# A change to a kernel

A Trainium2 kernel in Tile. Each change is traced through the code before it is run; then its result is given, and at the end why.

## The inputs

From the reference program:

~~~python
D_MODEL = 1024
BATCH = 1
SEQ = 512
DEPTH = 1
DEC_BATCH = 8
DEC_SEQ = 8
PAST_LEN = 2048
PAGE_SIZE = 128
D_FF = 2816
D_SSM = 2 * D_MODEL
SSD_HEAD_DIM = 64
SSD_HEADS = D_SSM // SSD_HEAD_DIM
SSD_GROUPS = 4
D_STATE = 128
D_CONV = 4
CONV_DIM = D_SSM + 2 * SSD_GROUPS * D_STATE
SSD_CHUNK = 128
ATT_HEAD_DIM = 64
ATT_HEADS = D_MODEL // ATT_HEAD_DIM
KV_HEADS = 4
Q_PER_KV = ATT_HEADS // KV_HEADS
ATT_DIM = ATT_HEADS * ATT_HEAD_DIM
KV_DIM = KV_HEADS * ATT_HEAD_DIM
Q_BLOCK = 128
IN_DIM = D_SSM + CONV_DIM + SSD_HEADS + ATT_DIM + 2 * KV_DIM + ATT_HEADS + 2 * D_MODEL
RMS_EPS = 1e-6
kernel_name = 'hybrid_ssd_fox_macaron_step'
~~~

The reference program's inputs, by name, type and shape:

~~~text
x_prompt: float32 [1, 512, 1024]
x_sample: float32 [8, 8, 1024]
cache_k: float32 [1, 160, 128, 4, 64]
cache_v: float32 [1, 160, 128, 4, 64]
cache_logf: float32 [1, 160, 128, 16]
state_ssm: float32 [1, 8, 32, 64, 128]
state_conv: float32 [1, 8, 3, 3072]
page_table: int32 [8, 16]
ffn1_norm: float32 [1, 1024]
ffn1_w_gate: float32 [1, 1024, 2816]
ffn1_w_up: float32 [1, 1024, 2816]
ffn1_w_down: float32 [1, 2816, 1024]
mix_norm: float32 [1, 1024]
w_in: float32 [1, 1024, 8752]
conv_w: float32 [1, 4, 3072]
conv_b: float32 [1, 3072]
dt_bias: float32 [1, 32]
a_log: float32 [1, 32]
d_skip: float32 [1, 32]
ssd_norm: float32 [1, 2048]
q_norm: float32 [1, 64]
k_norm: float32 [1, 64]
b_f: float32 [1, 16]
w_ssd_proj: float32 [1, 2048, 1024]
w_attn_proj: float32 [1, 1024, 1024]
w_out: float32 [1, 1024, 1024]
ffn2_norm: float32 [1, 1024]
ffn2_w_gate: float32 [1, 1024, 2816]
ffn2_w_up: float32 [1, 1024, 2816]
ffn2_w_down: float32 [1, 2816, 1024]
~~~

## The kernel

This version passes the check below. Parts that the changes do not touch are left out, as marked.

~~~python
from contextlib import ExitStack
import numpy as np
import concourse.bass as bass
import concourse.tile as tile
from concourse import mybir
F32 = mybir.dt.float32
F32R = mybir.dt.float32r
I32 = mybir.dt.int32
AF = mybir.ActivationFunctionType
ALU = mybir.AluOpType
AX = mybir.AxisListType
PSUM = bass.MemoryType.PSUM
DRAM = bass.MemoryType.DRAM
P = 128
OFFSET = 3000
D = 1024
NP = 512
NS = 64
NT = NP + NS
HT = NT // 2
B = 8
T = 8
DFF = 2816
NF = DFF // P
DSSM = 2048
CONV = 3072
NPG = 16
NPOOL = 160
EPS = 1e-6
BIG = 1e30
CZ, CX, CB, CC, CDT = 0, 2048, 4096, 4608, 5120
CQ, CK, CV, CF, CGS, CGA = 5152, 6176, 6432, 6688, 6704, 7728
_o = 0
COFF = {}
for _n, _w in (("id", P), ("one", P), ("cm", P), ("mT", P), ("smT", NS), ("sgn", 1),
               ("ev", 1), ("od", 1), ("kb", 4), ("hE", 38), ("scan", NT), ("sm", B * NS), ("rq", 4), ("page", P)):
    COFF[_n] = (_o, _w)
    _o += _w
NCONST = _o
def constants():
    c = np.zeros((P, NCONST), np.float32)
    def put(n, a):
        o, w = COFF[n]
        c[: a.shape[0], o:o + w] = a
# ... lines 45 to 61 left out
    put("scan", np.concatenate([np.tile(row_a, (32, 1)), np.tile(row_c, (16, 1))]) * 1.0)
    tr = i % T
# ... lines 64 to 67 left out
    return c
def ap3(ap, offset, dims):
    return bass.AP(tensor=ap.tensor, offset=ap.offset + offset, ap=[list(d) for d in dims])
def build(ctx, tc, A, O):
    nc = tc.nc
    uid = [0]
    def tl(pool, shape, dt=F32, tag=None, bufs=None):
        uid[0] += 1
        kw = {} if bufs is None else {"bufs": bufs}
        return pool.tile(shape, dt, tag=tag, name=f"{tag}_{uid[0]}", **kw)
    def pool(name, bufs=1, **kw):
        return tc.tile_pool(name=name, bufs=bufs, **kw)
    mm = nc.tensor.matmul
    act = nc.scalar.activation
    V = nc.vector
    G = nc.gpsimd
    constp = ctx.enter_context(pool("const"))
    wp = ctx.enter_context(pool("w"))
    xp = ctx.enter_context(pool("x", bufs=8))
    tp = ctx.enter_context(pool("tmp", bufs=2))
    accp = ctx.enter_context(pool("acc", bufs=2, space=PSUM))
# ... lines 89 to 92 left out
    ident = tl(constp, [P, P], tag="ident")
    nc.scalar.dma_start(out=ident, in_=A["consts"][:, :P])
    def C(n, rows=P):
        o, w = COFF[n]
        return cst[:rows, o - P:o - P + w]
    def bank(tag, bufs=None):
        return tl(sp, [P, 512], tag=tag, bufs=bufs)
    def tr():
        return bank("tr", 2)
    def sm():
        return bank("mm", 2)
    def pv():
        return bank("pv", 2)
    wide = [True, 0]
    def acc():
        wide[1] += 1
        if wide[0] and wide[1] % 2:
            return pv()[:, :HT]
        return tl(accp, [P, 512], tag="acc")[:, :HT]
    def soon():
        return tc.high_priority(offset=OFFSET)
    def hs(half):
        return slice(half * HT, (half + 1) * HT)
    def stage(src, k0, nk, c0, ncol, q=nc.sync):
        st = tl(wp, [P, nk, ncol], tag="stage", bufs=4)
        q.dma_start(out=st, in_=src[k0 * P:(k0 + nk) * P, c0:c0 + ncol].rearrange("(k p) c -> p k c", p=P))
        return st
    turn = [0]
    share = [0]
    def split(view, nk, m=P):
        hi = tl(wp, [P, nk, m], F32R, tag="whi", bufs=4)
        lo = tl(wp, [P, nk, m], F32R, tag="wlo", bufs=4)
        turn[0] += 1
        e = G if share[0] and turn[0] % share[0] == 0 else V
        with soon():
            act(hi, view, AF.Copy)
            e.tensor_tensor(lo, view, hi.bitcast(F32), ALU.subtract)
        return hi, lo
    class Cols:
        def __init__(self, src, c0, k0=0, nk=8, width=256):
            self.src, self.c0, self.k0, self.nk, self.width = src, c0, k0, nk, width
            self.at = None
        def load(self, j, queues=(nc.sync, nc.sync, nc.sync)):
            per = self.width // P
            if self.at != j // per:
                self.at = j // per
                self.st = []
                for k in range(0, self.nk, 4):
                    n = min(4, self.nk - k)
                    self.st.append((n, stage(self.src, self.k0 + k, n, self.c0 + self.at * self.width, self.width, queues[k // 4])))
            return self
        def get(self, j):
            per = self.width // P
            self.load(j)
            o = (j % per) * P
            w = []
            for n, st in self.st:
                hi, lo = split(st[:, :, o:o + P], n)
                w += [(hi[:, i, :], lo[:, i, :]) for i in range(n)]
            return w
    def mm3(out, w, xs, half, first=True, last=True):
        n = len(w)
        for i, ((hi, lo), (xh, xl)) in enumerate(zip(w, xs)):
            a, b = xh[:, hs(half)], xl[:, hs(half)]
            mm(out, lhsT=hi, rhs=a, start=first and i == 0, stop=False)
            mm(out, lhsT=hi, rhs=b, start=False, stop=False)
            mm(out, lhsT=lo, rhs=a, start=False, stop=last and i == n - 1)
    def hilo(hp, view, tagh, tagl, scale=None, n=NT, bufs=None):
        hi = tl(hp, [P, n], F32R, tag=tagh, bufs=bufs)
        lo = tl(hp, [P, n], F32R, tag=tagl, bufs=bufs)
        if scale is None:
            act(hi, view, AF.Copy)
            V.tensor_tensor(lo, view, hi.bitcast(F32), ALU.subtract)
        else:
            act(hi, view, AF.Copy, scale=scale)
            V.scalar_tensor_tensor(lo, view, scale, hi.bitcast(F32), ALU.mult, ALU.subtract)
        return hi, lo
# ... lines 170 to 177 left out
        for _ in range(3):
# ... lines 179 to 182 left out
    def spread(y, base, r):
        t = tr()
        for c in range(4):
            mm(t[:, c * P:(c + 1) * P], lhsT=y[:, c:c + 1].to_broadcast([P, P]), rhs=ident, start=True, stop=True)
        act(r[:, :NP], t, AF.Copy)
        t = sm()
        if base:
            mm(t[:, :NS], lhsT=y[:, 4:5].to_broadcast([P, P]), rhs=ident[:, NS:], start=True, stop=True)
        else:
            mm(t[:, :NS], lhsT=y[:NS, 4:5].to_broadcast([NS, P]), rhs=ident[:NS, :NS], start=True, stop=True)
        act(r[:, NP:], t[:, :NS], AF.Copy)
        return r
    def rowscale(s, inv, r):
        with soon():
            t = tr()
            mm(t, lhsT=C("one"), rhs=s[:, :NP], start=True, stop=True)
            t2 = sm()
            mm(t2[:, :NS], lhsT=C("one"), rhs=s[:, NP:], start=True, stop=True)
            V.transpose(r[:, :NP], t)
            V.transpose(r[:, NP:], t2[:, :NS])
            x = tl(tp, [P, NT // 32], tag="rsx", bufs=1)
            V.tensor_scalar(x, r.rearrange("p (b t) -> p b t", t=32)[:, :, 0], inv, EPS, ALU.mult, ALU.add)
            y = rsqrt(x, NT // 32)
            V.transpose(r, y.unsqueeze(2).to_broadcast([P, NT // 32, 32]))
            return r
    class Norm:
        def __init__(self, wcol, sqp=None):
            self.wcol, self.xs, self.n, self.sqp = wcol, [], 0, sqp
        def add(self, h, squares=True):
            k = self.n
            self.xs.append(hilo(xp, h, "xh", "xl", scale=P1[:, self.wcol + k:self.wcol + k + 1]))
            self.n += 1
            if not squares:
                return
            if k == 0:
                self.s = tl(self.sqp, [P, NT], tag="ssq", bufs=1)
                act(self.s, h, AF.Square)
            else:
                q = tl(tp, [P, NT], tag="sq", bufs=1)
                act(q, h, AF.Square)
                G.tensor_tensor(self.s, self.s, q, ALU.add)
        def finish(self):
            self.r = rowscale(self.s, 1.0 / D, tl(tp, [P, NT], tag="rbc", bufs=1))
    def silu_half(out, hv, rp):
        n = hv.shape[-1]
        for o0 in range(0, n, HT):
            th = tl(rp, [P, HT], tag="th", bufs=2)
            act(th, hv[:, o0:o0 + HT], AF.Tanh)
            V.scalar_tensor_tensor(out[:, o0:o0 + HT], th, 1.0, hv[:, o0:o0 + HT], ALU.add, ALU.mult)
    hD = tl(dram, [P, 8, NT], tag="hD")
    scD = tl(dram, [P, 24, 24], tag="scD")
# ... lines 234 to 237 left out
    mattD = tl(dram, [P, 8, NT], tag="mattD")
    thD = tl(dram, [P, 16, NT], tag="thD")
    zD = tl(dram, [P, 16, NT], tag="zD")
    def ffn(nrm, cg, wu, wd, hts, done):
        cu = Cols(wu, 0)
        with pool("hid", reuse_waits="tile") as hidp, pool("ffnt", bufs=2, reuse_waits="tile") as fp:
            for lo_f, hi_f in ((0, 12), (12, NF)):
                hid = []
# ... lines 246 to 271 left out
                for j in range(8):
# ... lines 273 to 279 left out
                    if hi_f == NF:
                        done(j)
    with pool("h1", reuse_waits="tile") as hp:
        hts = [tl(hp, [P, NT], tag=f"h{k}") for k in range(8)]
        nrm1 = Norm(0)
        with pool("xin", side="right", reuse_waits="tile") as xi:
            su = xi
            xin = [tl(xi, [P, D], tag=f"xin{c}") for c in range(5)]
# ... lines 288 to 321 left out
            nrm1.r = spread(rsqrt(x0, 5), 0, tl(tp, [P, NT], tag="rbc", bufs=1))
        with pool("setup2", side="right", reuse_waits="tile") as su:
            q = nc.scalar
            r1 = tl(su, [66, P], tag="r1")
            def rows(o, ap, n):
                q.dma_start(out=r1[o:o + n, :], in_=ap.rearrange("o (k p) -> (o k) p", p=P))
            rows(0, A["ffn1_norm"], 8)
# ... lines 329 to 382 left out
            q.dma_start(out=scD, in_=scT)
        with pool("lg", side="right", reuse_waits="tile") as lp:
            pcol = tl(lp, [P, 1], I32, tag="pcol")
            nc.scalar.dma_start(out=pcol, in_=A["page_table"].rearrange("b n -> (b n)").unsqueeze(1))
# ... lines 387 to 392 left out
                V.tensor_tensor_scan(pf[:, h, :], C("one"), lg[:, :, h], 0.0, ALU.mult, ALU.add)
# ... lines 394 to 410 left out
        def done1(j):
            nrm2.add(hts[j])
            nc.scalar.dma_start(out=hD[:, j, :], in_=hts[j])
        ffn(nrm1, cg, A["ffn1_w_up"][0], A["ffn1_w_down"][0], hts, done1)
        nrm2.finish()
    xs, rbc = nrm2.xs, nrm2.r
    share[0] = 2
    wide[0] = False
    win = A["w_in"][0]
    def gates(n, c0):
        gc = Cols(win, c0)
        for j in range(8):
            w = gc.get(j)
            th = tl(mixp, [P, NT], tag="kf", bufs=2)
            for half in range(2):
                a = acc()
                mm3(a, w, xs, half)
                with soon():
                    V.scalar_tensor_tensor(th[:, hs(half)], a, 0.5, rbc[:, hs(half)], ALU.mult, ALU.mult)
            act(th, th, AF.Tanh)
            nc.scalar.dma_start(out=thD[:, n + j, :], in_=th)
    mixes = ExitStack()
    mixp = mixes.enter_context(pool("mix", reuse_waits="tile"))
    dtT, acsT = [], []
    TT = [tl(mixp, [P, 96], tag=f"TT{c}") for c in range(5)]
    with pool("dtf", reuse_waits="tile") as dp:
        w = []
        for k in range(0, 8, 4):
            stg = tl(wp, [P, 4, 48], tag="stage", bufs=4)
# ... lines 440 to 444 left out
        for half in range(2):
# ... lines 446 to 449 left out
        V.tensor_scalar(x0, x0, C("sgn", 48), bb, ALU.mult, ALU.add)
        e = tl(dp, [48, NT], tag="e")
        act(e, x0, AF.Abs)
        act(e, e, AF.Exp, scale=-1.0)
# ... lines 454 to 458 left out
        V.scalar_tensor_tensor(d1, w1, 1.0, e, ALU.subtract, ALU.subtract, reverse1=True)
        act(w1, ln, AF.Exp, scale=-1.0)
        V.tensor_tensor(d1, d1, w1, ALU.mult)
        V.tensor_tensor(ln, ln, d1, ALU.add)
        T3 = tl(dp, [96, NT], tag="T3")
# ... lines 464 to 467 left out
        cum = tl(dp, [48, NT], tag="cum")
        scm = tl(dp, [48, NT], tag="scm")
        nc.scalar.dma_start(out=scm, in_=A["consts"][:48, nkeep:nkeep + NT])
        V.tensor_tensor_scan(cum, scm, val, 0.0, ALU.mult, ALU.add)
        nc.scalar.dma_start(out=cumD, in_=cum)
        V.tensor_scalar(T3[32:48], T3[32:48], -1.0, None, ALU.mult)
        V.tensor_copy(T3[64:96], cum[:32])
        for c in range(5):
            n = P if c < 4 else NS
            t = tr()
            nc.tensor.transpose(t[:n, :96], T3[:, c * P:c * P + n], ident[:96, :96])
            V.tensor_copy(TT[c][:n], t[:n, :96])
# ... lines 480 to 486 left out
    for e in range(2):
        nc.scalar.dma_start(out=decp[e * 64:(e + 1) * 64], in_=ap3(decD, e * B, [(0, 64), (2 * B, 16), (1, B)]))
    qyp = ExitStack()
    yp = qyp.enter_context(pool("qy", side="right", reuse_waits="tile"))
    with pool("att", side="right", reuse_waits="tile") as ap:
        def project(w, out):
            for half in range(2):
                a = acc()
                mm3(a, w, xs, half)
                with soon():
                    V.tensor_tensor(out[:, hs(half)], a, rbc[:, hs(half)], ALU.mult)
        hp_, hq_ = pv(), sm()
        nhead = [0]
        def squares(kf):
            j = nhead[0]
            nhead[0] += 1
            sq = tl(tp, [P, NT], tag="sq", bufs=1)
            act(sq, kf, AF.Square)
            w = C("hE")[:, 18 - 2 * j:38 - 2 * j]
            mm(hp_[:20], lhsT=w, rhs=sq[:, :NP], start=j == 0, stop=j == 9)
            mm(hq_[:20, :NS], lhsT=w, rhs=sq[:, NP:], start=j == 0, stop=j == 9)
        def headnorm(kf, j, wcol, out):
            w = P1[:, wcol:wcol + 1]
            sel = tl(ap, [20, 2, 64], tag="bias", bufs=4)
            G.tensor_copy(sel, ident[:20, 2 * j:2 * j + 2].unsqueeze(2).to_broadcast([20, 2, 64]))
            sel = sel.rearrange("k e m -> k (e m)")
            t = tr()
            mm(t, lhsT=sel, rhs=hr[:, :NP], start=True, stop=True)
            V.scalar_tensor_tensor(out[:, :NP], kf[:, :NP], w, t, ALU.mult, ALU.mult)
            t = tr()
            mm(t[:, :NS], lhsT=sel, rhs=hr[:, NP:], start=True, stop=True)
            V.scalar_tensor_tensor(out[:, NP:], kf[:, NP:], w, t[:, :NS], ALU.mult, ALU.mult)
        def tokens(src, dst_p, dst_s, keep):
            res = []
            for c in range(5):
                n = P if c < 4 else NS
                t = tr()
                for p in range(2):
                    nc.tensor.transpose(t[:n, p * P:(p + 1) * P], src[p][:, c * P:c * P + n], ident)
                o = tl(ap, [P, 256], tag=f"{keep}{c}") if keep else tl(ap, [P, 256], tag="PTs", bufs=2)
                act(o[:n], t[:n, :256], AF.Copy)
                dst = dst_p.rearrange("a b s k d -> (a b s) (k d)")[c * P:(c + 1) * P] if c < 4 else \
                    dst_s.rearrange("a b s k d -> (a b s) (k d)")
                nc.scalar.dma_start(out=dst, in_=o[:n])
                res.append(o)
            return res
# ... lines 533 to 595 left out
                    G.tensor_copy(qz[e * 64:(e + 1) * 64, p, :, e, g, :],
                                  qt[j][e * 64:(e + 1) * 64, NP:].rearrange("d (b t) -> d b t", t=T))
        tokens(khat, O["k_p"], O["k_s"], None)
        newb = tl(ap, [P, B, NS], tag="newb")
        cn = tl(ap, [P, NS], tag="cn")
        nc.scalar.dma_start(out=cn, in_=ap3(cumD, 32 * NT + NP, [(NT, 16), (0, T), (1, NS)]))
        nc.scalar.dma_start(out=newb, in_=A["consts"][:, nkeep + NT:nkeep + NT + B * NS].rearrange("p (b s) -> p b s", s=NS))
        G.tensor_tensor(newb, newb, cn.unsqueeze(1).to_broadcast([P, B, NS]), ALU.add)
        def prompt_pair(p, g):
            q = qt[p * 4 + g]
            ob = pv()
            cbs = []
            for e in range(2):
                h = (2 * p + e) * 4 + g
                cb = tl(ap, [P, NP], tag="bias", bufs=4)
                nc.sync.dma_start(out=cb, in_=ap3(cumD, (32 + h) * NT, [(0, P), (1, NP)]))
                cbs.append(cb)
            for i in range(3, -1, -1):
                n = (i + 1) * P
                ss = []
                for e in range(2):
                    G.tensor_tensor(cbs[e][:, i * P:n], cbs[e][:, i * P:n], C("cm"), ALU.add)
                    ss.append(sm())
                    mm(ss[e][:, :n], lhsT=q[e * 64:(e + 1) * 64, i * P:(i + 1) * P], rhs=khat[p][e * 64:(e + 1) * 64, :n],
                       start=True, stop=True)
                pts = []
                for e in range(2):
                    lt = tl(ap, [P, 512], tag="L", bufs=4)
                    mn = tl(tp, [P, 1], tag="mn", bufs=4)
                    V.tensor_tensor_reduce(lt[:, :n], cbs[e][:, :n], ss[e][:, :n], 1.0, 3e38, ALU.add, ALU.min, mn)
                    sum_ = tl(tp, [P, 1], tag="sum", bufs=4)
                    act(lt[:, :n], lt[:, :n], AF.Exp, bias=mn, scale=-1.0, accum_out=sum_)
                    V.reciprocal(sum_, sum_)
                    V.tensor_scalar(lt[:, :n], lt[:, :n], sum_, None, ALU.mult)
                    t = sm()
                    for j in range(i + 1):
                        nc.tensor.transpose(t[:, j * P:(j + 1) * P], lt[:, j * P:(j + 1) * P], ident)
                    ptt = tl(ap, [P, 512], tag="PT", bufs=3)
                    V.tensor_copy(ptt[:, :n], t[:, :n])
                    pts.append(ptt)
                for j in range(i + 1):
                    for e in range(2):
                        kv = 2 * p + e
                        mm(ob[e * 64:(e + 1) * 64, i * P:(i + 1) * P], lhsT=vtok[j][:, kv * 64:(kv + 1) * 64],
                           rhs=pts[e][:, j * P:(j + 1) * P], start=j == 0, stop=j == i)
            y = tl(yp, [P, NT], tag="qy", bufs=10)
            act(y[:, :NP], ob, AF.Copy)
            return y
        ksrc = A["cache_k"].rearrange("o n (s u) k d -> (o n s) (u k d)", u=4)
        vsrc = A["cache_v"].rearrange("o n (s u) k d -> (o n s) (u k d)", u=4)
        ys = tl(ap, [P, 2, 4, NS], tag="ys")
        def gather(tag, src, b, q):
            k = tl(ap, [P, 4, 256], tag=tag, bufs=4)
            G.indirect_dma_start(out=k.rearrange("p u c -> p (u c)"), out_offset=None, in_=src,
                                 in_offset=bass.IndirectOffsetOnAxis(ap=pidx[:, b, q:q + 1], axis=0))
            return k
        def sample(b):
            mx = tl(tp, [P, 5], tag="mxs")
            lts = []
            for jq in range(4):
                kk = gather("kk", ksrc, b, jq)
                kT = []
                for p in range(2):
                    kT.append(tl(ap, [P, 512], tag="kT", bufs=3))
                    t = tr()
                    for i in range(4):
                        nc.tensor.transpose(t[:, i * P:(i + 1) * P], kk[:, i, p * P:(p + 1) * P], ident)
                    act(kT[p], t, AF.Copy)
                s = tr()
                for kv in range(4):
# ... lines 666 to 687 left out
            V.tensor_tensor(rs[:, 1:2], rs[:, 0:1], C("ev"), ALU.mult)
            V.tensor_tensor(rs[:, 2:3], rs[:, 0:1], C("od"), ALU.mult)
# ... lines 690 to 713 left out
            tv = t[:, :P].rearrange("d (p e g t) -> d p e g t", p=2, e=2, g=4)
            for e in range(2):
                V.tensor_copy(ys[e * 64:(e + 1) * 64, :, :, b * T:(b + 1) * T], tv[e * 64:(e + 1) * 64, :, e, :, :])
        yt = []
        for b in range(B):
            yt.append(prompt_pair(b // 4, b % 4))
            sample(b)
        for p in range(2):
            for g in range(4):
                G.tensor_copy(yt[p * 4 + g][:, NP:], ys[:, p, g, :])
        gates(0, CGA)
        gc = Cols(win, CZ)
        for j in range(16):
            w = gc.get(j)
            zr = tl(mixp, [P, NT], tag="kf", bufs=2)
            for half in range(2):
                a = acc()
                mm3(a, w, xs, half)
                with soon():
                    V.scalar_tensor_tensor(zr[:, hs(half)], a, 0.5, rbc[:, hs(half)], ALU.mult, ALU.mult)
            th = tl(tp, [P, NT], tag="sq", bufs=1)
            act(th, zr, AF.Tanh)
            V.scalar_tensor_tensor(zr, th, 1.0, zr, ALU.add, ALU.mult)
            nc.scalar.dma_start(out=zD[:, j, :], in_=zr)
    with qyp:
        with pool("yhl", reuse_waits="tile") as yhp:
            yhl = [hilo(yhp, y, "yh", "yl", bufs=8) for y in yt]
            wa = A["w_attn_proj"][0]
            for j in range(8):
# ... lines 743 to 757 left out
                for half in range(2):
                    a = acc()
                    mm3(a, w, yhl, half)
                    with soon():
                        V.scalar_tensor_tensor(mt[:, hs(half)], th[:, hs(half)], 1.0, a, ALU.add, ALU.mult)
                nc.scalar.dma_start(out=mattD[:, j, :], in_=mt)
    sa = mixes.enter_context(pool("ssdacc", reuse_waits="tile"))
    with pool("xz", side="right", reuse_waits="tile") as xz, pool("ssd", side="right", reuse_waits="tile") as wk:
        accs = [tl(sa, [P, NT], tag=f"accs{j}") for j in range(8)]
        cz = tl(wk, [P, B, 32], tag="cz")
        lastb = tl(wk, [P, 5, 32], tag="h0", bufs=3)
        nc.scalar.dma_start(out=lastb[:, :4, :], in_=ap3(acsD, (P - 1) * 32, [(0, P), (P * 32, 4), (1, 32)]))
        nc.scalar.dma_start(out=lastb[:NS, 4, :], in_=ap3(acsD, (NP + T - 1) * 32, [(T * 32, B), (0, T), (1, 32)]))
        wdec = tl(mixp, [P, 5, 32], tag="wdec")
        for c in range(5):
            n = P if c < 4 else NS
            V.tensor_tensor(wdec[:n, c, :], lastb[:n, c, :], TT[c][:n, 64:96], ALU.subtract)
            act(wdec[:n, c, :], wdec[:n, c, :], AF.Exp)
            V.tensor_tensor(wdec[:n, c, :], wdec[:n, c, :], TT[c][:n, :32], ALU.mult)
        decb = tl(mixp, [P, 4, 32], tag="decb")
        act(decb, lastb[:, :4, :], AF.Exp)
        def conv_tile(ct, w, prev, out):
            xr = tl(xz, [P, 3 + NP + B * (T + 3)], tag="xr", bufs=2)
            xsamp = xr[:, 3 + NP:]
            G.memset(xr[:, :3], 0.0)
            G.tensor_copy(xsamp[:, :3 * B], prev)
            a = acc()
            mm3(a, w, xs, 0)
            with soon():
                V.tensor_tensor(xr[:, 3:3 + HT], a, rbc[:, hs(0)], ALU.mult)
            full = tl(accp, [P, 512], tag="acc")
            a = full[:, :HT]
            mm3(a, w, xs, 1)
            with soon():
                V.tensor_tensor(xr[:, 3 + HT:3 + NP], a[:, :NP - HT], rbc[:, HT:NP], ALU.mult)
            with soon():
                V.tensor_tensor(xsamp[:, 3 * B:].rearrange("p (t b) -> p b t", b=B), a[:, NP - HT:].rearrange("p (b t) -> p b t", t=T),
                                rbc[:, NP:].rearrange("p (b t) -> p b t", t=T), ALU.mult)
            n = 3 + (T + 3) * B
            with soon():
                t = full[:n, 512 - P:]
                nc.tensor.transpose(t, xr[:, NP:], ident)
                tt = tl(wk, [n, P], tag="tt", bufs=1)
                act(tt, t, AF.Copy)
            nc.scalar.dma_start(out=O["conv_p"][0, 0, :, ct * P:(ct + 1) * P], in_=tt[:3])
            for j in range(3):
                r = 3 + (T + j) * B
                nc.scalar.dma_start(out=O["conv_s"][0, :, j, ct * P:(ct + 1) * P], in_=tt[r:r + B])
            cv = tl(mixp, [P, NT], tag="kf", bufs=2)
            wc = lambda j: P2[:, j * 24 + ct:j * 24 + ct + 1]
            act(cv[:, :NP], xr[:, :NP], AF.Identity, bias=P1[:, 40 + ct:41 + ct], scale=wc(0))
            act(cv[:, NP:], xsamp[:, :NS], AF.Identity, bias=P1[:, 40 + ct:41 + ct], scale=wc(0))
            for j in range(1, 4):
                V.scalar_tensor_tensor(cv[:, :NP], xr[:, j:j + NP], wc(j), cv[:, :NP], ALU.mult, ALU.add)
                V.scalar_tensor_tensor(cv[:, NP:], xsamp[:, j * B:j * B + NS], wc(j), cv[:, NP:], ALU.mult, ALU.add)
            os = out[:, NP:].rearrange("p (b t) -> p t b", t=T)
            cs = cv[:, NP:].rearrange("p (t b) -> p t b", b=B)
            act(out[:, :NP], cv[:, :NP], AF.Tanh)
            act(os, cs, AF.Tanh)
            V.scalar_tensor_tensor(out[:, :NP], out[:, :NP], 1.0, cv[:, :NP], ALU.add, ALU.mult)
            V.scalar_tensor_tensor(os, os, 1.0, cs, ALU.add, ALU.mult)
        def group_in(g):
            scT = tl(wk, [P, 6, 24], tag="scT", bufs=2)
            nc.sync.dma_start(out=scT[:, :4, :], in_=scD[:, 4 * g:4 * g + 4, :])
            nc.sync.dma_start(out=scT[:, 4:, :], in_=ap3(scD, (16 + g) * 24, [scD.ap[0], (4 * 24, 2), (1, 24)]))
            bT = tl(xz, [P, NT], tag="bT", bufs=2)
            conv_tile(16 + g, Cols(win, CB + g * P, width=P).get(0), scT[:, 4, :], bT)
            cT = tl(xz, [P, NT], tag="cT", bufs=2)
            conv_tile(20 + g, Cols(win, CC + g * P, width=P).get(0), scT[:, 5, :], cT)
            xc = Cols(win, CX + g * 512)
            xg = tl(xz, [P, 4, NT], tag="xg", bufs=2)
            for i in range(4):
                conv_tile(4 * g + i, xc.get(i), scT[:, i, :], xg[:, i, :])
            return bT, cT, xg
        def group_scan(g, bT, cT, xg):
            G.memset(cz, 0.0)
            for h in range(2):
                G.tensor_copy(cz[:, 4 * h:4 * h + 4, h * T:(h + 1) * T],
                              cT[:, NP + h * 32:NP + (h + 1) * 32].rearrange("p (b t) -> p b t", t=T))
            ysq = tl(wk, [P, NT], tag="ssq", bufs=2)
            yhl = []
            def gate(o0, n):
                zt = tl(xz, [P, 4, P], tag="zt", bufs=1)[:, :, :n]
                nc.sync.dma_start(out=zt, in_=zD[:, 4 * g:4 * g + 4, o0:o0 + n])
                yv = xg[:, :, o0:o0 + n]
                G.tensor_tensor(yv, yv, zt, ALU.mult)
                q = tl(tp, [P, 4, P], tag="sq", bufs=1)[:, :, :n]
                act(q, yv, AF.Square)
                G.tensor_tensor(q[:, :2, :], q[:, :2, :], q[:, 2:, :], ALU.add)
                G.tensor_tensor(ysq[:, o0:o0 + n], q[:, 0, :], q[:, 1, :], ALU.add)
            def halves(half):
                for i in range(4):
                    if half == 0:
                        yhl.append((tl(wk, [P, NT], F32R, tag="ygh", bufs=4), tl(wk, [P, NT], F32R, tag="ygl", bufs=4)))
                    w = P1[:, 24 + 4 * g + i:25 + 4 * g + i]
                    hi, lo = yhl[i][0][:, hs(half)], yhl[i][1][:, hs(half)]
                    act(hi, xg[:, i, hs(half)], AF.Copy, scale=w)
                    V.scalar_tensor_tensor(lo, xg[:, i, hs(half)], w, hi.bitcast(F32), ALU.mult, ALU.subtract)
            def updates(x, bp):
                xh = tl(wk, [NS, 512], F32R, tag="hT", bufs=2)
                act(xh, x, AF.Copy)
                V.tensor_tensor(x, x, xh.bitcast(F32), ALU.subtract)
                bh = tl(wk, [NS, P], F32R, tag="cbm", bufs=2)
                act(bh, bp, AF.Copy)
                bl = tl(wk, [NS, P], tag="cbm", bufs=2)
                V.tensor_tensor(bl, bp, bh.bitcast(F32), ALU.subtract)
                res = []
                for h in range(2):
# ... lines 866 to 874 left out
                    G.tensor_tensor(bs, br.unsqueeze(1).to_broadcast([96, 4, P]), C("kb", 96).unsqueeze(2).to_broadcast([96, 4, P]), ALU.mult)
                    res.append((xs_, bs))
                return res
            def chunk(c, hst):
                n = P if c < 4 else NS
                o0 = c * P
                s = sm()
                mm(s[:n, :n], lhsT=bT[:, o0:o0 + n], rhs=cT[:, o0:o0 + n], start=True, stop=True)
                cbm = tl(wk, [P, P], tag="cbm", bufs=2)
                V.tensor_tensor(cbm[:n, :n], s[:n, :n], C("mT") if c < 4 else C("smT", NS), ALU.mult)
                abs_, dks = [], []
                for r0 in (0, 4):
# ... lines 887 to 890 left out
                    dv = dk[:n, :, :n]
                    for r in range(4):
                        a0 = 64 + g * 8 + r0 + r
                        V.tensor_scalar(dv[:, r, :], abv[:, r, :], TT[c][:n, a0:a0 + 1], 0.0, ALU.subtract, ALU.min)
                    act(dv, dv, AF.Exp)
                    V.tensor_tensor(dv, dv, cbm[:n, :n].unsqueeze(1).to_broadcast([n, 4, n]), ALU.mult)
                    if 0 < c < 4:
                        act(ab, ab, AF.Exp)
                        G.tensor_tensor(ab, ab, cT[:, o0:o0 + P].unsqueeze(1).to_broadcast([P, 4, P]), ALU.mult)
                    abs_.append(ab)
# ... lines 901 to 928 left out
            def carry(c, hst, xde, bt):
                s = sm()
                mm(s, lhsT=bt, rhs=xde.rearrange("s r p -> s (r p)"), start=True, stop=True)
                hn = tl(wk, [P, 8, 64], tag="hst", bufs=2)
                if c == 0:
                    act(hn.rearrange("n r p -> n (r p)"), s, AF.Copy)
                else:
                    G.tensor_tensor(hn, hst, decb[:, c, g * 8:(g + 1) * 8].unsqueeze(2).to_broadcast([P, 8, 64]), ALU.mult)
                    V.tensor_tensor(hn.rearrange("n r p -> n (r p)"), hn.rearrange("n r p -> n (r p)"), s, ALU.add)
                return hn
# ... lines 939 to 986 left out
            nc.scalar.dma_start(out=ap3(O["ssm_p"][0, 0], g * 8 * 64 * P, [(P, P), (P * P, 4), (1, P)]),
                                in_=oo.rearrange("p (i n) -> p i n", n=P))
            return ysq, yhl
        def group_out(g, ysq, ys_):
            E = V if g == 3 else G
            rg = rowscale(ysq, 1.0 / 512, ysq)
            cw = Cols(A["w_ssd_proj"][0], 0, k0=4 * g, nk=4)
            for j in range(8):
                w = cw.get(j)
                for half in range(2):
                    a = acc()
                    mm3(a, w, ys_, half)
                    if g == 0:
                        with soon():
                            V.tensor_tensor(accs[j][:, hs(half)], a, rg[:, hs(half)], ALU.mult)
                    else:
                        u = tl(wk, [P, HT], tag="u", bufs=2)
                        V.tensor_tensor(u, a, rg[:, hs(half)], ALU.mult)
                        E.tensor_tensor(accs[j][:, hs(half)], accs[j][:, hs(half)], u, ALU.add)
        nxt = group_in(0)
        for g in range(4):
            cur = nxt
            gated = group_scan(g, *cur)
            if g < 3:
                nxt = group_in(g + 1)
            else:
                gates(8, CGS)
            group_out(g, *gated)
    hp2 = ctx.enter_context(pool("h2", side="right", reuse_waits="tile"))
    hts = [tl(hp2, [P, NT], tag=f"h{k}") for k in range(8)]
    with mixes:
        with pool("mg", reuse_waits="tile") as mg:
            mhl = []
            for j in range(8):
                th = tl(xp, [P, NT], tag="xh")
                nc.sync.dma_start(out=th, in_=thD[:, 8 + j, :])
                mt = tl(xp, [P, NT], tag="xl")
                nc.scalar.dma_start(out=mt, in_=mattD[:, j, :])
                V.scalar_tensor_tensor(th, th, 1.0, accs[j], ALU.add, ALU.mult)
                V.tensor_tensor(th, th, mt, ALU.add)
                mhl.append(hilo(mg, th, "mh", "ml", bufs=8))
            for j in range(8):
                nc.scalar.dma_start(out=hts[j], in_=hD[:, j, :])
            wide[0] = True
            co = Cols(A["w_out"][0], 0)
            nrm3 = Norm(16, mg)
            for j in range(8):
                w = co.get(j)
                for half in range(2):
                    a = acc()
# ... lines 1037 to 1042 left out
            share[0] = 0
    with pool("out", bufs=2, reuse_waits="tile") as op:
        def done2(j):
            o = tl(op, [P, 5, P], tag="out")
            t = tr()
            for c in range(4):
                nc.tensor.transpose(t[:, c * P:(c + 1) * P], hts[j][:, c * P:(c + 1) * P], ident)
            act(o[:, :4, :].rearrange("p c d -> p (c d)"), t, AF.Copy)
            t = sm()
            nc.tensor.transpose(t[:NS, :P], hts[j][:, NP:], ident)
            V.tensor_copy(o[:NS, 4, :], t[:NS, :P])
            nc.scalar.dma_start(out=O["y_p"][0, :, j * P:(j + 1) * P].rearrange("(c p) d -> p c d", p=P), in_=o[:, :4, :])
            nc.sync.dma_start(out=O["y_s"].rearrange("b t d -> (b t) d")[:, j * P:(j + 1) * P], in_=o[:NS, 4, :])
        ffn(nrm3, Cols(A["ffn2_w_gate"][0], 0), A["ffn2_w_up"][0], A["ffn2_w_down"][0], hts, done2)
_INS = ["x_prompt", "x_sample", "cache_k", "cache_v", "cache_logf", "state_ssm", "state_conv", "page_table",
# ... lines 1058 to 1060 left out
_OUTS = [("y_p", (1, 512, 1024)), ("y_s", (8, 8, 1024)), ("k_p", (1, 1, 512, 4, 64)), ("v_p", (1, 1, 512, 4, 64)),
# ... lines 1062 to 1064 left out
def program(inputs):
# ... lines 1066 to 1068 left out
    for name in _INS + ["consts"]:
        v = constants() if name == "consts" else np.ascontiguousarray(inputs[name])
        arrays[f"in_{name}_dram"] = v
        a[name] = nc.dram_tensor(f"in_{name}_dram", v.shape, mybir.dt.from_np(v.dtype), kind="ExternalInput").ap()
    for i, (name, shape) in enumerate(_OUTS):
        o[name] = nc.dram_tensor(f"out_{i}_dram", shape, F32, kind="ExternalOutput").ap()
# ... lines 1075 to 1077 left out
def kernel(**inputs):
    from concourse.bass_utils import run_bass_kernel_spmd
    nc, arrays = program(inputs)
    r = run_bass_kernel_spmd(nc, [arrays], core_ids=[0])
    return tuple(r.results[0][f"out_{i}_dram"] for i in range(len(_OUTS)))
~~~

## The check

Each version is built for the chip and then run in the instruction-level simulator with its race detector on. The run must end, and the outputs must be finite and agree with the reference within bounds. A version can fail by a data race, a semaphore race, a deadlock, NaN or inf, wrong values, a read of memory that it has not written, or a refusal by the build. The simulator fills memory that was never written with NaN and refuses most reads of bytes that still belong to an earlier tile. Tile gives a tile its slot at its first write; tiles of one tag take their slots in the order in which the code first writes them, while other ready work may be reordered; a deadlock over slots is found when the kernel is built.

## Change 1, to the kernel above

~~~diff
--- before.py
+++ after.py
@@ -32,8 +32,8 @@
 CQ, CK, CV, CF, CGS, CGA = 5152, 6176, 6432, 6688, 6704, 7728
 _o = 0
 COFF = {}
-for _n, _w in (("id", P), ("one", P), ("cm", P), ("mT", P), ("smT", NS), ("sgn", 1),
-               ("ev", 1), ("od", 1), ("kb", 4), ("hE", 38), ("scan", NT), ("sm", B * NS), ("rq", 4), ("page", P)):
+for _n, _w in (("id", P), ("one", P), ("mT", P), ("smT", NS), ("sgn", 1),
+               ("ev", 1), ("od", 1), ("kb", 4), ("hE", 38), ("scan", NT), ("sm", B * NS), ("rq", 4), ("page", P), ("cm", P)):
     COFF[_n] = (_o, _w)
     _o += _w
 NCONST = _o
@@ -417,23 +417,21 @@
     share[0] = 2
     wide[0] = False
     win = A["w_in"][0]
-    def gates(n, c0):
-        gc = Cols(win, c0)
-        for j in range(8):
-            w = gc.get(j)
-            th = tl(mixp, [P, NT], tag="kf", bufs=2)
-            for half in range(2):
-                a = acc()
-                mm3(a, w, xs, half)
-                with soon():
-                    V.scalar_tensor_tensor(th[:, hs(half)], a, 0.5, rbc[:, hs(half)], ALU.mult, ALU.mult)
-            act(th, th, AF.Tanh)
-            nc.scalar.dma_start(out=thD[:, n + j, :], in_=th)
+    def gate_tile(gc, j, to):
+        w = gc.get(j)
+        th = tl(mixp, [P, NT], tag="kf", bufs=2)
+        for half in range(2):
+            a = acc()
+            mm3(a, w, xs, half)
+            with soon():
+                V.scalar_tensor_tensor(th[:, hs(half)], a, 0.5, rbc[:, hs(half)], ALU.mult, ALU.mult)
+        act(th, th, AF.Tanh)
+        nc.scalar.dma_start(out=thD[:, to, :], in_=th)
     mixes = ExitStack()
     mixp = mixes.enter_context(pool("mix", reuse_waits="tile"))
     dtT, acsT = [], []
     TT = [tl(mixp, [P, 96], tag=f"TT{c}") for c in range(5)]
-    with pool("dtf", reuse_waits="tile") as dp:
+    with pool("dtf", side="right", reuse_waits="tile") as dp:
         w = []
         for k in range(0, 8, 4):
             stg = tl(wp, [P, 4, 48], tag="stage", bufs=4)
@@ -471,7 +469,7 @@
         V.tensor_tensor_scan(cum, scm, val, 0.0, ALU.mult, ALU.add)
         nc.scalar.dma_start(out=cumD, in_=cum)
         V.tensor_scalar(T3[32:48], T3[32:48], -1.0, None, ALU.mult)
-        V.tensor_copy(T3[64:96], cum[:32])
+        V.tensor_scalar(T3[64:96], cum[:32], -1.0, None, ALU.mult)
         for c in range(5):
             n = P if c < 4 else NS
             t = tr()
@@ -487,7 +485,7 @@
     for e in range(2):
         nc.scalar.dma_start(out=decp[e * 64:(e + 1) * 64], in_=ap3(decD, e * B, [(0, 64), (2 * B, 16), (1, B)]))
     qyp = ExitStack()
-    yp = qyp.enter_context(pool("qy", side="right", reuse_waits="tile"))
+    yp = qyp.enter_context(pool("qy", reuse_waits="tile"))
     with pool("att", side="right", reuse_waits="tile") as ap:
         def project(w, out):
             for half in range(2):
@@ -596,6 +594,8 @@
                     G.tensor_copy(qz[e * 64:(e + 1) * 64, p, :, e, g, :],
                                   qt[j][e * 64:(e + 1) * 64, NP:].rearrange("d (b t) -> d b t", t=T))
         tokens(khat, O["k_p"], O["k_s"], None)
+        cm = tl(ap, [P, P], tag="cm")
+        nc.scalar.dma_start(out=cm, in_=A["consts"][:, COFF["cm"][0]:COFF["cm"][0] + P])
         newb = tl(ap, [P, B, NS], tag="newb")
         cn = tl(ap, [P, NS], tag="cn")
         nc.scalar.dma_start(out=cn, in_=ap3(cumD, 32 * NT + NP, [(NT, 16), (0, T), (1, NS)]))
@@ -614,7 +614,7 @@
                 n = (i + 1) * P
                 ss = []
                 for e in range(2):
-                    G.tensor_tensor(cbs[e][:, i * P:n], cbs[e][:, i * P:n], C("cm"), ALU.add)
+                    G.tensor_tensor(cbs[e][:, i * P:n], cbs[e][:, i * P:n], cm, ALU.add)
                     ss.append(sm())
                     mm(ss[e][:, :n], lhsT=q[e * 64:(e + 1) * 64, i * P:(i + 1) * P], rhs=khat[p][e * 64:(e + 1) * 64, :n],
                        start=True, stop=True)
@@ -714,17 +714,9 @@
             tv = t[:, :P].rearrange("d (p e g t) -> d p e g t", p=2, e=2, g=4)
             for e in range(2):
                 V.tensor_copy(ys[e * 64:(e + 1) * 64, :, :, b * T:(b + 1) * T], tv[e * 64:(e + 1) * 64, :, e, :, :])
-        yt = []
-        for b in range(B):
-            yt.append(prompt_pair(b // 4, b % 4))
-            sample(b)
-        for p in range(2):
-            for g in range(4):
-                G.tensor_copy(yt[p * 4 + g][:, NP:], ys[:, p, g, :])
-        gates(0, CGA)
-        gc = Cols(win, CZ)
-        for j in range(16):
-            w = gc.get(j)
+        zc = Cols(win, CZ)
+        def silu_z(j):
+            w = zc.get(j)
             zr = tl(mixp, [P, NT], tag="kf", bufs=2)
             for half in range(2):
                 a = acc()
@@ -735,6 +727,73 @@
             act(th, zr, AF.Tanh)
             V.scalar_tensor_tensor(zr, th, 1.0, zr, ALU.add, ALU.mult)
             nc.scalar.dma_start(out=zD[:, j, :], in_=zr)
+        ga = Cols(win, CGA)
+        beside = [lambda j=j: gate_tile(ga, j, j) for j in range(8)] + [lambda j=j: silu_z(j) for j in range(16)]
+        yt = []
+        for b in range(B):
+            yt.append(prompt_pair(b // 4, b % 4))
+            sample(b)
+        for p in range(2):
+            for g in range(4):
+                G.tensor_copy(yt[p * 4 + g][:, NP:], ys[:, p, g, :])
+        for f in beside:
+            f()
+    xzs = ExitStack()
+    xz = xzs.enter_context(pool("xz", side="right", reuse_waits="tile"))
+    def conv_tile(ct, w, prev, out):
+        xr = tl(xz, [P, 3 + NP + B * (T + 3)], tag="xr", bufs=2)
+        xsamp = xr[:, 3 + NP:]
+        G.memset(xr[:, :3], 0.0)
+        G.tensor_copy(xsamp[:, :3 * B], prev)
+        a = acc()
+        mm3(a, w, xs, 0)
+        with soon():
+            V.tensor_tensor(xr[:, 3:3 + HT], a, rbc[:, hs(0)], ALU.mult)
+        full = tl(accp, [P, 512], tag="acc")
+        a = full[:, :HT]
+        mm3(a, w, xs, 1)
+        with soon():
+            V.tensor_tensor(xr[:, 3 + HT:3 + NP], a[:, :NP - HT], rbc[:, HT:NP], ALU.mult)
+        with soon():
+            V.tensor_tensor(xsamp[:, 3 * B:].rearrange("p (t b) -> p b t", b=B), a[:, NP - HT:].rearrange("p (b t) -> p b t", t=T),
+                            rbc[:, NP:].rearrange("p (b t) -> p b t", t=T), ALU.mult)
+        n = 3 + (T + 3) * B
+        with soon():
+            t = full[:n, 512 - P:]
+            nc.tensor.transpose(t, xr[:, NP:], ident)
+            tt = tl(xz, [n, P], tag="tt", bufs=1)
+            act(tt, t, AF.Copy)
+        nc.scalar.dma_start(out=O["conv_p"][0, 0, :, ct * P:(ct + 1) * P], in_=tt[:3])
+        for j in range(3):
+            r = 3 + (T + j) * B
+            nc.scalar.dma_start(out=O["conv_s"][0, :, j, ct * P:(ct + 1) * P], in_=tt[r:r + B])
+        cv = tl(mixp, [P, NT], tag="kf", bufs=2)
+        wc = lambda j: P2[:, j * 24 + ct:j * 24 + ct + 1]
+        act(cv[:, :NP], xr[:, :NP], AF.Identity, bias=P1[:, 40 + ct:41 + ct], scale=wc(0))
+        act(cv[:, NP:], xsamp[:, :NS], AF.Identity, bias=P1[:, 40 + ct:41 + ct], scale=wc(0))
+        for j in range(1, 4):
+            V.scalar_tensor_tensor(cv[:, :NP], xr[:, j:j + NP], wc(j), cv[:, :NP], ALU.mult, ALU.add)
+            V.scalar_tensor_tensor(cv[:, NP:], xsamp[:, j * B:j * B + NS], wc(j), cv[:, NP:], ALU.mult, ALU.add)
+        os = out[:, NP:].rearrange("p (b t) -> p t b", t=T)
+        cs = cv[:, NP:].rearrange("p (t b) -> p t b", b=B)
+        act(out[:, :NP], cv[:, :NP], AF.Tanh)
+        act(os, cs, AF.Tanh)
+        V.scalar_tensor_tensor(out[:, :NP], out[:, :NP], 1.0, cv[:, :NP], ALU.add, ALU.mult)
+        V.scalar_tensor_tensor(os, os, 1.0, cs, ALU.add, ALU.mult)
+    def group_in(g):
+        scT = tl(xz, [P, 6, 24], tag="scT", bufs=2)
+        nc.sync.dma_start(out=scT[:, :4, :], in_=scD[:, 4 * g:4 * g + 4, :])
+        nc.sync.dma_start(out=scT[:, 4:, :], in_=ap3(scD, (16 + g) * 24, [scD.ap[0], (4 * 24, 2), (1, 24)]))
+        bT = tl(xz, [P, NT], tag="bT", bufs=2)
+        conv_tile(16 + g, Cols(win, CB + g * P, width=P).get(0), scT[:, 4, :], bT)
+        cT = tl(xz, [P, NT], tag="cT", bufs=2)
+        conv_tile(20 + g, Cols(win, CC + g * P, width=P).get(0), scT[:, 5, :], cT)
+        xc = Cols(win, CX + g * 512)
+        xg = tl(xz, [P, 4, NT], tag="xg", bufs=2)
+        for i in range(4):
+            conv_tile(4 * g + i, xc.get(i), scT[:, i, :], xg[:, i, :])
+        return bT, cT, xg
+    nxt = group_in(0)
     with qyp:
         with pool("yhl", reuse_waits="tile") as yhp:
             yhl = [hilo(yhp, y, "yh", "yl", bufs=8) for y in yt]
@@ -762,7 +821,7 @@
                         V.scalar_tensor_tensor(mt[:, hs(half)], th[:, hs(half)], 1.0, a, ALU.add, ALU.mult)
                 nc.scalar.dma_start(out=mattD[:, j, :], in_=mt)
     sa = mixes.enter_context(pool("ssdacc", reuse_waits="tile"))
-    with pool("xz", side="right", reuse_waits="tile") as xz, pool("ssd", side="right", reuse_waits="tile") as wk:
+    with xzs, pool("ssd", side="right", reuse_waits="tile") as wk:
         accs = [tl(sa, [P, NT], tag=f"accs{j}") for j in range(8)]
         cz = tl(wk, [P, B, 32], tag="cz")
         lastb = tl(wk, [P, 5, 32], tag="h0", bufs=3)
@@ -771,64 +830,11 @@
         wdec = tl(mixp, [P, 5, 32], tag="wdec")
         for c in range(5):
             n = P if c < 4 else NS
-            V.tensor_tensor(wdec[:n, c, :], lastb[:n, c, :], TT[c][:n, 64:96], ALU.subtract)
+            V.tensor_tensor(wdec[:n, c, :], TT[c][:n, 64:96], lastb[:n, c, :], ALU.subtract)
             act(wdec[:n, c, :], wdec[:n, c, :], AF.Exp)
             V.tensor_tensor(wdec[:n, c, :], wdec[:n, c, :], TT[c][:n, :32], ALU.mult)
         decb = tl(mixp, [P, 4, 32], tag="decb")
-        act(decb, lastb[:, :4, :], AF.Exp)
-        def conv_tile(ct, w, prev, out):
-            xr = tl(xz, [P, 3 + NP + B * (T + 3)], tag="xr", bufs=2)
-            xsamp = xr[:, 3 + NP:]
-            G.memset(xr[:, :3], 0.0)
-            G.tensor_copy(xsamp[:, :3 * B], prev)
-            a = acc()
-            mm3(a, w, xs, 0)
-            with soon():
-                V.tensor_tensor(xr[:, 3:3 + HT], a, rbc[:, hs(0)], ALU.mult)
-            full = tl(accp, [P, 512], tag="acc")
-            a = full[:, :HT]
-            mm3(a, w, xs, 1)
-            with soon():
-                V.tensor_tensor(xr[:, 3 + HT:3 + NP], a[:, :NP - HT], rbc[:, HT:NP], ALU.mult)
-            with soon():
-                V.tensor_tensor(xsamp[:, 3 * B:].rearrange("p (t b) -> p b t", b=B), a[:, NP - HT:].rearrange("p (b t) -> p b t", t=T),
-                                rbc[:, NP:].rearrange("p (b t) -> p b t", t=T), ALU.mult)
-            n = 3 + (T + 3) * B
-            with soon():
-                t = full[:n, 512 - P:]
-                nc.tensor.transpose(t, xr[:, NP:], ident)
-                tt = tl(wk, [n, P], tag="tt", bufs=1)
-                act(tt, t, AF.Copy)
-            nc.scalar.dma_start(out=O["conv_p"][0, 0, :, ct * P:(ct + 1) * P], in_=tt[:3])
-            for j in range(3):
-                r = 3 + (T + j) * B
-                nc.scalar.dma_start(out=O["conv_s"][0, :, j, ct * P:(ct + 1) * P], in_=tt[r:r + B])
-            cv = tl(mixp, [P, NT], tag="kf", bufs=2)
-            wc = lambda j: P2[:, j * 24 + ct:j * 24 + ct + 1]
-            act(cv[:, :NP], xr[:, :NP], AF.Identity, bias=P1[:, 40 + ct:41 + ct], scale=wc(0))
-            act(cv[:, NP:], xsamp[:, :NS], AF.Identity, bias=P1[:, 40 + ct:41 + ct], scale=wc(0))
-            for j in range(1, 4):
-                V.scalar_tensor_tensor(cv[:, :NP], xr[:, j:j + NP], wc(j), cv[:, :NP], ALU.mult, ALU.add)
-                V.scalar_tensor_tensor(cv[:, NP:], xsamp[:, j * B:j * B + NS], wc(j), cv[:, NP:], ALU.mult, ALU.add)
-            os = out[:, NP:].rearrange("p (b t) -> p t b", t=T)
-            cs = cv[:, NP:].rearrange("p (t b) -> p t b", b=B)
-            act(out[:, :NP], cv[:, :NP], AF.Tanh)
-            act(os, cs, AF.Tanh)
-            V.scalar_tensor_tensor(out[:, :NP], out[:, :NP], 1.0, cv[:, :NP], ALU.add, ALU.mult)
-            V.scalar_tensor_tensor(os, os, 1.0, cs, ALU.add, ALU.mult)
-        def group_in(g):
-            scT = tl(wk, [P, 6, 24], tag="scT", bufs=2)
-            nc.sync.dma_start(out=scT[:, :4, :], in_=scD[:, 4 * g:4 * g + 4, :])
-            nc.sync.dma_start(out=scT[:, 4:, :], in_=ap3(scD, (16 + g) * 24, [scD.ap[0], (4 * 24, 2), (1, 24)]))
-            bT = tl(xz, [P, NT], tag="bT", bufs=2)
-            conv_tile(16 + g, Cols(win, CB + g * P, width=P).get(0), scT[:, 4, :], bT)
-            cT = tl(xz, [P, NT], tag="cT", bufs=2)
-            conv_tile(20 + g, Cols(win, CC + g * P, width=P).get(0), scT[:, 5, :], cT)
-            xc = Cols(win, CX + g * 512)
-            xg = tl(xz, [P, 4, NT], tag="xg", bufs=2)
-            for i in range(4):
-                conv_tile(4 * g + i, xc.get(i), scT[:, i, :], xg[:, i, :])
-            return bT, cT, xg
+        act(decb, lastb[:, :4, :], AF.Exp, scale=-1.0)
         def group_scan(g, bT, cT, xg):
             G.memset(cz, 0.0)
             for h in range(2):
@@ -857,9 +863,9 @@
                 xh = tl(wk, [NS, 512], F32R, tag="hT", bufs=2)
                 act(xh, x, AF.Copy)
                 V.tensor_tensor(x, x, xh.bitcast(F32), ALU.subtract)
-                bh = tl(wk, [NS, P], F32R, tag="cbm", bufs=2)
+                bh = tl(wk, [NS, P], F32R, tag="cbm", bufs=3)
                 act(bh, bp, AF.Copy)
-                bl = tl(wk, [NS, P], tag="cbm", bufs=2)
+                bl = tl(wk, [NS, P], tag="cbm", bufs=3)
                 V.tensor_tensor(bl, bp, bh.bitcast(F32), ALU.subtract)
                 res = []
                 for h in range(2):
@@ -880,7 +886,7 @@
                 o0 = c * P
                 s = sm()
                 mm(s[:n, :n], lhsT=bT[:, o0:o0 + n], rhs=cT[:, o0:o0 + n], start=True, stop=True)
-                cbm = tl(wk, [P, P], tag="cbm", bufs=2)
+                cbm = tl(wk, [P, P], tag="cbm", bufs=3)
                 V.tensor_tensor(cbm[:n, :n], s[:n, :n], C("mT") if c < 4 else C("smT", NS), ALU.mult)
                 abs_, dks = [], []
                 for r0 in (0, 4):
@@ -891,9 +897,8 @@
                     dv = dk[:n, :, :n]
                     for r in range(4):
                         a0 = 64 + g * 8 + r0 + r
-                        V.tensor_scalar(dv[:, r, :], abv[:, r, :], TT[c][:n, a0:a0 + 1], 0.0, ALU.subtract, ALU.min)
-                    act(dv, dv, AF.Exp)
-                    V.tensor_tensor(dv, dv, cbm[:n, :n].unsqueeze(1).to_broadcast([n, 4, n]), ALU.mult)
+                        act(dv[:, r, :], abv[:, r, :], AF.Exp, bias=TT[c][:n, a0:a0 + 1])
+                    V.scalar_tensor_tensor(dv, dv, 1.0, cbm[:n, :n].unsqueeze(1).to_broadcast([n, 4, n]), ALU.min, ALU.mult)
                     if 0 < c < 4:
                         act(ab, ab, AF.Exp)
                         G.tensor_tensor(ab, ab, cT[:, o0:o0 + P].unsqueeze(1).to_broadcast([P, 4, P]), ALU.mult)
@@ -1003,14 +1008,16 @@
                         u = tl(wk, [P, HT], tag="u", bufs=2)
                         V.tensor_tensor(u, a, rg[:, hs(half)], ALU.mult)
                         E.tensor_tensor(accs[j][:, hs(half)], accs[j][:, hs(half)], u, ALU.add)
-        nxt = group_in(0)
+        gs = Cols(win, CGS)
+        late = iter(range(8))
         for g in range(4):
             cur = nxt
             gated = group_scan(g, *cur)
             if g < 3:
                 nxt = group_in(g + 1)
-            else:
-                gates(8, CGS)
+            for _ in range((2,0,0,6)[g]):
+                j = next(late)
+                gate_tile(gs, j, 8 + j)
             group_out(g, *gated)
     hp2 = ctx.enter_context(pool("h2", side="right", reuse_waits="tile"))
     hts = [tl(hp2, [P, NT], tag=f"h{k}") for k in range(8)]
~~~

### Trace

1. The hunks in order.
 - `COFF`: "cm" goes from third place to last; every name from "mT" on loses 128 in offset.
 - `gates` becomes `gate_tile(gc, j, to)`: tags "kf" and "acc", DRAM `thD`.
 - Pool "dtf" goes to the right side.
 - `T3[64:96]` now holds `-cum`.
 - Pool "qy" goes to the left side.
 - A new tile "cm" [128,128] in "att", filled by a DMA and read by GpSimd.
 - `silu_z`, `ga` and `beside` replace two loops.
 - `conv_tile` and `group_in` move ahead of the attention projection; "tt" and "scT" move from "ssd" to "xz"; "xz" opens early through `xzs`; `group_in(0)` is called there.
 - `wdec` has its operands swapped and `decb` gets `scale=-1.0`.
 - "cbm" gets 3 slots.
 - The decay becomes an Exp with bias, followed by min and mult.
 - The CGS gates are split (2,0,0,6) over the groups.

2. Constants. `put("cm", ...)` and `C(n)` both go through `COFF`, so they move together. "id" stays at 0, which is what `A["consts"][:, :P]` loads. The load of `scm` at `nkeep` followed by "sm" at `nkeep + NT` fits `nkeep` being the offset of "scan", and the order scan, sm is kept. "cm" now lies beyond the kept part, so `C("cm")` would run off `cst`; the only printed use becomes `cm`. Line 89 on and the uses of "rq" and "page" are left out.

3. Who writes `cm` before it is read? `nc.scalar.dma_start(out=cm, in_=A["consts"][:, COFF["cm"][0]:COFF["cm"][0] + P])` fills all 128 by 128 values, before the first `prompt_pair`. The GpSimd add has its inputs and output in SBUF, which that engine may access. Tile orders the read after the DMA. "att" grows by 512 bytes per partition and the kept constants shrink by 512.

4. Sign, all readers. `V.tensor_scalar(T3[64:96], cum[:32], -1.0, None, ALU.mult)` has one tensor input, so no pair of inputs in different quadrants arises. The transposes put -a in `TT[c][:, 64:96]`. `wdec` was last - a. It is now `TT - lastb`, which is last - a only if `lastb` holds -last. `lastb` reads `acsD` by token rows of 32, the layout of `TT`, not the head-major layout of `cumD`. Its writer lies in 480-486, left out; `decb` with scale -1 gives exp(last) under the same reading, so the two printed readers agree. `decD` is read with head stride, the layout of `cum`, which is not negated. `cumD` is also written from `cum`, unchanged, so `cn` and `cb` keep their signs.

5. Decay. Old: exp(min(ab - a, 0)) * cbm. New: `act(dv[:, r, :], abv[:, r, :], AF.Exp, bias=TT[c][:n, a0:a0 + 1])`. The Trainium skill's ScalarE page says an activation computes func(scale * in + bias) with a per-partition pointer bias allowed, so this is exp(ab - a). Then min with 1.0 and mult by `cbm`: min(exp(x),1) = exp(min(x,0)). For g=0, r0=0, r=0 the column is 64; for g=3, r0=4, r=3 it is 64+24+7=95, the last of 96. Shapes: `dv` is [n,4,n], and the broadcast `cbm` is the same. All operands are in SBUF.

6. Can the Exp overflow? For masked pairs x is positive, up to the decay summed over a 128-token chunk; above about 88 fp32 gives inf. The next instruction takes min(inf,1)=1 and then times the zero of the mask, so 0 and no NaN follow. The in-place `dv` is not read elsewhere between in the printed lines. Whether x gets that large depends on inputs not printed, and an intermediate inf is consumed at once. This stays a small risk, not a finding.

7. `ab` is read by four ACT instructions, then for 0<c<4 overwritten by `act(ab, ab, AF.Exp)`. The write comes after the reads in program order, and Tile tracks the reuse.

8. Pools as stacks. Left: const, w, x, tmp, mix, qy, yhl. "yhl" closes, then `qyp`, then `mixes` adds "ssdacc" on top of "mix". Right: "dtf" closes before "att"; "att" closes before "xz"; "ssd" opens above "xz"; `with xzs, pool("ssd"...)` closes "ssd" first and "xz" next; "h2" opens after. Nesting holds on both sides. `mixes` closes with "mg" already gone.

9. Space at the new overlap. "xz" now stands beside "qy" and "yhl": xr 2*2412, tt 512, scT 2*576, bT and cT 4*2304, xg 2*9216, zt 2048, about 36 KB. "qy" is 23,040 and the two hi/lo sets 36,864 bytes. The later phase holds the same "xz" with "ssdacc" 18,432 and "ssd", whose printed tags (ygh and ygl 18,432, ssq 4608, hT, hst and more) already run to tens of KB. The totals cannot be formed, since several tags are left out. Moving tt and scT is neutral for the ssd phase; "cbm" adds 512, and the constants give back 512.

10. Names at the early `group_in(0)`. `conv_tile` uses `xz`, `mixp`, `accp`, `xs`, `rbc`, `P1`, `P2`, `ident`, and `group_in` also uses `scD`; no `wk` remains in either. `gate` in `group_scan` uses `xz`, now a variable of `build`. `rbc` and `xs` are live until the last gates. `scD` was written in "setup2".

11. Slots. `beside` runs 24 closures with `j=j` bound: thD 0 to 7, then zD 0 to 15, the old order. "bT", "cT" and "xg" have 2 slots: group 0 early, group 1 after `group_scan(0)`, group 2 after `group_out(0)`; group 2's slot was group 0's, whose readers are in earlier code. That rotation needs no forward wait.

12. Gates over groups. g=0 takes j=0,1; `at` is 0 for both, so its two stage tiles are finished before `group_out(0)` loads `cw`. g=3 takes j=2 to 7: `at` 1, 2, 3, each loaded fresh. 2+6=8, so `next(late)` never runs dry. Targets 8 to 15 of `thD` match the reads `thD[:, 8 + j, :]`. Had a pair been split across groups, its two stage tiles would be held while newer ones are loaded; (2,0,0,6) avoids that.

13. PSUM. `conv_tile` still uses one `acc` and one `full`, with `wide[0]` False, both from the 2-slot ring. The transpose goes into columns 384 to 511 of `full`, while `a` uses 0 to 287. Its input `xr` depends on all three copies out of `a` and the first half, so the accumulation group is over before the bits of the bank are cleared. The PSUM lines moved unchanged, and "cbm" with 3 slots only loosens a ring.

14. Weighing. No certain fault follows from a printed line. The riskiest new access is the negated `TT[c][:, 64:96]`, closed by `act(decb, lastb[:, :4, :], AF.Exp, scale=-1.0)` and the swapped `wdec`, on the reading that `acsD` comes from `TT`. Remaining risks are an overflow of the unclamped Exp, a left-out user of the old sign, and space. The forecast is a pass.

Verdict before the run: it passes the check (chance of passing: 79 in 100).

### Result

The version produced NaN or inf.

~~~text
NonfiniteError: dt.float32@ab_2259_12273_set+256:[[512, 128], [1, 128]]_acted has 435 nonfinite elements, 2.655029296875%
~~~

## Trying a fix

Step 6 raised this and wrongly let it go: `act(dv[:, r, :], abv[:, r, :], AF.Exp, bias=...)` itself is refused. Offset 256 is r = 2; 435 = 29*30/2 of 16384 fits a masked corner. The clamp must precede Exp; `min(a, ab)` does so and keeps the bias form.

~~~diff
--- before.py
+++ after.py
@@ -896,7 +896,9 @@
                     dk = tl(wk, [P, 4, P], tag="dk", bufs=3)
                     dv = dk[:n, :, :n]
+                    na = TT[c][:n, 64 + g * 8 + r0:68 + g * 8 + r0].unsqueeze(2).to_broadcast([n, 4, n])
+                    V.scalar_tensor_tensor(dv, na, -1.0, abv, ALU.mult, ALU.min)
                     for r in range(4):
                         a0 = 64 + g * 8 + r0 + r
-                        act(dv[:, r, :], abv[:, r, :], AF.Exp, bias=TT[c][:n, a0:a0 + 1])
+                        act(dv[:, r, :], dv[:, r, :], AF.Exp, bias=TT[c][:n, a0:a0 + 1])
                     V.scalar_tensor_tensor(dv, dv, 1.0, cbm[:n, :n].unsqueeze(1).to_broadcast([n, 4, n]), ALU.min, ALU.mult)
                     if 0 < c < 4:
~~~

`TT` holds -a, so the new Vector instruction writes min(a, ab), and Exp with bias -a sees at most 0 and returns at most 1. The mask multiply then gives the old decay. No tile or byte is added, and all operands start in the same quadrant. What remains is a left-out reader of the old sign or the writer of `acsD`, which the first failure may have hidden; the triangular count speaks for the signs of `ab` and `TT`. Chance of passing: 87 in 100.

The patched version passed the check.

The run confirms that clamping before the Exp ends the failure and that no second fault stood behind it in this check; the patched version was not run on a chip. It cures the fault by keeping every Exp argument at or below zero. It gives up part of the change: Vector gets back one instruction per four heads, and the later min with 1.0 is now redundant. The pass fits the signs of `TT` and `acsD`, whose writer is left out.

## Why change 1 failed

An intermediate counts: the simulator stops at an activation whose result is nonfinite, and a version fails there by NaN or inf even where later code would erase it. The rule comes from the check and its message. Before the change, `ALU.subtract, ALU.min` with 0.0 kept every argument at or below zero.

On a chip (not run), min(inf, 1) times the mask's zero is 0, and the bias is finite, so no NaN follows from the printed lines. Likely only the checker objects.

The trace in hindsight. Step 6 went wrong. It closed the overflow with "an intermediate inf is consumed at once" and called it "a small risk, not a finding", as if only outputs were watched. Step 5's identity, min(exp(x),1) = exp(min(x,0)), holds for the finished result and not for what the Exp writes.

The replaced line carried the warning: the clamp stood in front of the Exp, while the mask was applied only afterwards, so it guarded just those masked, positive arguments. The size of the decay is not printed, but a clamp moved past an Exp called for a forecast that weighed it more heavily. Step 14 ranked the sign change first; that sign is consistent in the printed readers, and the patched version passed with it in place. Step 13 also says too much: the transpose reads `xr[:, NP:]`, which holds nothing of the first half's copy. Both copies out of `full` do write into those columns, so its conclusion about the bank stands.

To carry over. When a clamp moves from before an Exp to after it, check the largest argument over all elements, masked ones included: in this check an inf in an intermediate fails even where a later min and mask would erase it.
